# A change to a kernel

A Trainium2 kernel in Tile. Each change is traced through the code before it is run; then its result is given, and at the end why.

## The inputs

From the reference program:

~~~python
D_MODEL = 1024
BATCH = 1
SEQ = 512
DEPTH = 2
N_MIXERS = 4
EXPAND = 2
D_INNER = EXPAND * D_MODEL
EPS = 1e-6
SSD_HEAD_DIM = 64
SSD_HEADS = D_INNER // SSD_HEAD_DIM
SSD_GROUPS = 8
SSD_HPG = SSD_HEADS // SSD_GROUPS
SSD_STATE = 128
SSD_CONV = 5
SSD_CHUNK = 128
SSD_CONV_DIM = D_INNER + 2 * SSD_GROUPS * SSD_STATE
SSD_PROJ = D_INNER + SSD_CONV_DIM + 2 * SSD_HEADS
GLA_HEADS = 4
GLA_DK = D_MODEL // 2 // GLA_HEADS
GLA_DV = D_INNER // GLA_HEADS
GLA_RANK = 16
GLA_NORMALIZER = 16.0
GLA_CHUNK = 64
GLA_QK = GLA_HEADS * GLA_DK
GLA_PROJ = 2 * GLA_QK + 2 * D_INNER + 2 * GLA_RANK
HY_ORDER = 2
HY_SHORT = 3
HY_EMB = 33
HY_BANDS = (HY_EMB - 1) // 2
HY_FFN = 64
HY_INNER = 2
HY_FAST_PCT = 0.3
HY_SLOW_PCT = 1.5
HY_TARGET = 1e-2
HY_PROJ = (HY_ORDER + 2) * D_INNER
HY_FILT = 2 * HY_ORDER * D_INNER
ML_HEADS = 4
ML_DH = D_INNER // ML_HEADS
ML_DK = ML_DH // 2
ML_CONV = 5
ML_CHUNK = 64
ML_PROJ = 3 * D_INNER + 4 * ML_HEADS
DEPTH_2 = 1
CONV_CH = D_MODEL // 2
def setup_inputs(seed=0):
    out = dict(first_inputs(seed))
    for name, value in second_inputs(seed + 1).items():
        if name != "x":
            out[name + "_2"] = value
    return out
def setup_inputs(seed=0):
    import zlib
    import numpy as np
    out = dict(_drawn_inputs(seed))
    spreads = {}
    factors = {'ssd_d': 5.594,
     'ssd_gnorm': 3.005,
     'gla_norm': 3.199,
     'gla_b_gate': 8.0,
     'gla_onorm': 6.421,
     'norm_mix_g_2': 6.617,
     'conv_b_2': 4.364,
     'conv_ln_g_2': 7.59,
     'conv_ln_b_2': 8.0,
     'q_norm_g_2': 8.0,
     'kv_norm_g_2': 8.0,
     'norm_xattn_g_2': 8.0,
     'norm_mem_g_2': 8.0,
     'norm_mlp_g_2': 10.12,
     'final_norm_g_2': 7.969}
    for name, (base, spread) in spreads.items():
        noise = np.random.default_rng([zlib.crc32(name.encode()), seed]).standard_normal(out[name].shape)
        drawn = base * np.exp(spread * noise) if base else spread * noise
        out[name] = jnp.asarray(drawn.astype(out[name].dtype))
    for name, factor in factors.items():
        out[name] = (out[name] * factor).astype(out[name].dtype)
    return out
~~~

## The kernel

This version passes the check below. Parts that the changes do not touch are left out, as marked.

~~~python
import math
import numpy as np
from contextlib import ExitStack, contextmanager
import concourse.bass as bass
import concourse.tile as tile
from concourse import mybir
from concourse.masks import make_identity
from concourse._compat import with_exitstack
F32 = mybir.dt.float32
F32R = mybir.dt.float32r
I32 = mybir.dt.int32
U32 = mybir.dt.uint32
AF = mybir.ActivationFunctionType
ALU = mybir.AluOpType
PSUM = bass.MemoryType.PSUM
DRAM = bass.MemoryType.DRAM
P = 128
S = 512
NT = 4
D = 1024
KD = 8
EPS = 1e-6
BIG = 1.0e30
EARLY = 60
WSP = 4
PMM = 3
class Cols:
    def __init__(self, kb, items):
        self.kb = kb
        self.at = {}
        rows = 0
        for name, ap, n in items:
            self.at[name] = rows
            rows += n
        nt = (rows + P - 1) // P
        self.cols = kb.const.tile([P, nt * P], F32, name="cols")
        self.todo = [[] for _ in range(nt)]
        for name, ap, n in items:
            r = self.at[name]
            d = 0
            while d < n:
                t, o = divmod(r + d, P)
                m = min(n - d, P - o)
                self.todo[t].append((o, m, ap[d : d + m]))
                d += m
    def load(self, tiles=None):
        nc, kb = self.kb.nc, self.kb
        for t, parts in enumerate(self.todo):
            if tiles is not None and t not in tiles:
                continue
            raw = kb.act.tile([P, P], F32, tag="colraw", name="colraw", bufs=2)
            used = max(o + m for o, m, _ in parts)
            for o, m, ap in parts:
                nc.scalar.dma_start(raw[o : o + m], ap)
            ps = kb.psc.tile([P, P], F32, tag="sc", name="colps")
            nc.tensor.transpose(ps[:, :used], raw[:used], kb.ident[:used, :used])
            nc.scalar.copy(self.cols[:, t * P : t * P + used], ps[:, :used])
    def __call__(self, name, i=0):
        c = self.at[name] + i
        return self.cols[:, c : c + 1]
class KB:
    def __init__(self, ctx, tc, I, out):
        self.tc, self.nc, self.I, self.out = tc, tc.nc, I, out
        nc = self.nc
        pool = lambda name, bufs, **k: ctx.enter_context(tc.tile_pool(name=name, bufs=bufs, **k))
        self.const = pool("const", 1)
        self.wraw = pool("wraw", 2)
        self.wsp = pool("wsp", WSP)
        self.act = pool("act", 1)
        self.pmm = pool("pmm", PMM, space=PSUM)
        self.psc = pool("psc", 8 - PMM, space=PSUM)
        self.dram = pool("dram", 1, space=DRAM)
        self.ident = self.const.tile([P, P], F32, name="ident")
        make_identity(nc, self.ident)
        self.ones = self.const.tile([P, P], F32, name="ones")
        nc.gpsimd.memset(self.ones, 1.0)
        self.mhalf = self.const.tile([P, 8], F32, name="mhalf")
        nc.gpsimd.memset(self.mhalf, -0.5)
        self.hT = self.const.tile([P, KD, S], F32, name="hT")
        self.uh = self.const.tile([P, KD, S], F32R, name="uh")
        self.ul = self.const.tile([P, KD, S], F32R, name="ul")
    def chunk_mask(self, pool):
        nc = self.nc
        m = pool.tile([P, S], F32, name="chmask")
        nc.gpsimd.memset(m, 1.0)
        nc.gpsimd.memset(m.rearrange("p (c l) -> p c l", l=P)[:, :, 0:1], 0.0)
        return m
    def early(self):
        return self.tc.high_priority(offset=EARLY)
    @contextmanager
    def later(self, n):
        self.tc.cur_priority += n
        yield
        self.tc.cur_priority -= n
    def load_w(self, src, k):
        raw = self.wraw.tile([P, 2048], F32, tag="w", name="wraw")
        n = src.shape[1]
        v = raw[:, : k * n].rearrange("p (k n) -> p k n", n=n)
        with self.early():
            self.nc.sync.dma_start(v, src.rearrange("(k p) n -> p k n", p=P))
        return v
    def split(self, v):
        nc = self.nc
        k, n = v.shape[1], v.shape[2]
        hi = self.wsp.tile([P, 1024], F32R, tag="wh", name="whi")[:, : k * n].rearrange("p (k n) -> p k n", n=n)
        lo = self.wsp.tile([P, 1024], F32R, tag="wl", name="wlo")[:, : k * n].rearrange("p (k n) -> p k n", n=n)
        with self.early():
            nc.scalar.copy(hi, v)
            nc.vector.tensor_tensor(out=lo, in0=v, in1=hi.bitcast(F32), op=ALU.subtract)
        return hi, lo
    def mm3(self, out, ah, al, bh, bl, start, stop):
        nc = self.nc
        nc.tensor.matmul(out, lhsT=ah, rhs=bh, start=start, stop=False)
        nc.tensor.matmul(out, lhsT=ah, rhs=bl, start=False, stop=False)
        nc.tensor.matmul(out, lhsT=al, rhs=bh, start=False, stop=stop)
    def chan(self, W, c0, m, emit, xh=None, xl=None, k=KD):
        xh = self.uh if xh is None else xh
        xl = self.ul if xl is None else xl
        n = xh.shape[2]
        per = 2048 // (k * P)
        for i0 in range(0, m, per):
            g = min(per, m - i0)
            raw = self.load_w(W[:, c0 + i0 * P : c0 + (i0 + g) * P], k)
            step = max(1, 1024 // (k * P))
            for j0 in range(0, g, step):
                gg = min(step, g - j0)
                hi, lo = self.split(raw[:, :, j0 * P : (j0 + gg) * P])
                for j in range(gg):
                    ps = self.pmm.tile([P, S], F32, tag="mm", name="mmps")
                    for kk in range(k):
                        self.mm3(ps[:, :n], hi[:, kk, j * P : (j + 1) * P], lo[:, kk, j * P : (j + 1) * P],
                                 xh[:, kk, :], xl[:, kk, :], kk == 0, kk == k - 1)
                    emit(i0 + j0 + j, ps[:, :n])
    def tok(self, W, c0, emit, xh=None, xl=None, k=KD, width=256):
        xh = self.uh if xh is None else xh
        xl = self.ul if xl is None else xl
        nt = xh.shape[2] // P
        raw = self.load_w(W[:, c0 : c0 + width], k)
        q = max(1, 1024 // width)
        parts = []
        for k0 in range(0, k, q):
            parts.append(self.split(raw[:, k0 : min(k, k0 + q), :]))
        for t in range(nt):
            ps = self.pmm.tile([P, S], F32, tag="mm", name="mmps")
            for kk in range(k):
                hi, lo = parts[kk // q]
                self.mm3(ps[:, :width], xh[:, kk, t * P : (t + 1) * P], xl[:, kk, t * P : (t + 1) * P],
                         hi[:, kk % q, :], lo[:, kk % q, :], kk == 0, kk == k - 1)
            emit(t, ps[:, :width])
    def hilo(self, hi, lo, src, scale):
        nc = self.nc
        nc.scalar.activation(hi, src, AF.Copy, scale=scale) if not isinstance(scale, float) or scale != 1.0 else nc.scalar.copy(hi, src)
        if isinstance(scale, float) and scale == 1.0:
            nc.vector.tensor_tensor(out=lo, in0=src, in1=hi.bitcast(F32), op=ALU.subtract)
        else:
            nc.vector.scalar_tensor_tensor(out=lo, in0=src, scalar=scale, in1=hi.bitcast(F32),
                                           op0=ALU.mult, op1=ALU.subtract)
    def sums(self, acc):
        nc = self.nc
        n = acc.shape[1] // P
        ps = self.psc.tile([P, NT, 2], F32, tag="sc", name="stps")
        for j in range(n):
            nc.tensor.matmul(ps[:, j, 0:1], lhsT=acc[:, j * P : (j + 1) * P], rhs=self.ones[:, 0:1], start=True, stop=True)
        return ps[:, :n, 0]
    def power(self, dst, src):
        self.nc.gpsimd.tensor_tensor(out=dst, in0=src, in1=self.mhalf[:, : src.shape[1]], op=ALU.pow)
    def rstd_from_sums(self, acc, width, name):
        nc = self.nc
        sm = self.sums(acc)
        n = sm.shape[1]
        ms = self.act.tile([P, n], F32, tag="ms", name="ms", bufs=2)
        nc.vector.tensor_scalar(out=ms, in0=sm, scalar1=1.0 / width, scalar2=EPS, op0=ALU.mult, op1=ALU.add)
        rs = self.const.tile([P, n], F32, name=name)
        self.power(rs, ms)
        return rs
    def row_bcast(self, rs, dst):
        nc = self.nc
        n = rs.shape[1]
        ps = self.psc.tile([P, S], F32, tag="sc", name="rbps")
        for j in range(n):
            nc.tensor.matmul(ps[:, j * P : (j + 1) * P], lhsT=rs[:, j : j + 1].to_broadcast([P, P]), rhs=self.ident,
                             start=True, stop=True)
        nc.scalar.copy(dst, ps[:, : n * P])
    def squares(self, src, acc, first, scale=1.0):
        nc = self.nc
        if first:
            nc.scalar.activation(acc, src, AF.Square, scale=scale)
        else:
            sq = self.act.tile([P, S], F32, tag="sq", name="sq")
            nc.scalar.activation(sq, src, AF.Square, scale=scale)
            nc.vector.tensor_tensor(out=acc, in0=acc, in1=sq, op=ALU.add)
    def norm(self, gname, name):
        acc = self.act.tile([P, S], F32, tag="nacc", name="nacc", bufs=2)
        for k in range(KD):
            self.squares(self.hT[:, k, :], acc, k == 0)
            self.hilo(self.uh[:, k, :], self.ul[:, k, :], self.hT[:, k, :], self.cols(gname, k))
        rs = self.rstd_from_sums(acc, D, name)
        R = self.const.tile([P, S], F32, tag="R", name="R")
        self.row_bcast(rs, R)
        rh = self.const.tile([P, NT], F32, name=name + "h")
        self.nc.vector.tensor_scalar(out=rh, in0=rs, scalar1=0.5, scalar2=None, op0=ALU.mult)
        return rs, rh, R
    def load_x(self, x, gname):
        nc = self.nc
        xr = x.rearrange("(t p) d -> t p d", p=P)
        st = self.const.tile([P, 3, NT], F32, name="xstat")
        xt, xs = [], []
        for t in range(NT):
            a = self.wsp.tile([P, D], F32, tag="wh", name="xt")
            nc.sync.dma_start(a, xr[t])
            xt.append(a)
        for t in range(NT):
            b = self.wsp.tile([P, D], F32, tag="wl", name="xs")
            nc.scalar.activation(b, xt[t], AF.Square, accum_out=st[:, 0, t : t + 1])
            nc.vector.tensor_scalar(out=st[:, 1, t : t + 1], in0=st[:, 0, t : t + 1], scalar1=1.0 / D, scalar2=EPS,
                                    op0=ALU.mult, op1=ALU.add)
            nc.gpsimd.tensor_tensor(out=st[:, 2, t : t + 1], in0=st[:, 1, t : t + 1], in1=self.mhalf[:, 0:1], op=ALU.pow)
            nc.vector.tensor_scalar(out=b, in0=xt[t], scalar1=st[:, 2, t : t + 1], scalar2=None, op0=ALU.mult)
            xs.append(b)
        for k in range(KD):
            ps = self.psc.tile([P, S], F32, tag="sc", name="xps")
            for t in range(NT):
                nc.tensor.transpose(ps[:, t * P : (t + 1) * P], xs[t][:, k * P : (k + 1) * P], self.ident)
            self.hilo(self.uh[:, k, :], self.ul[:, k, :], ps, self.cols(gname, k))
        for k in range(KD):
            ps = self.psc.tile([P, S], F32, tag="sc", name="xps")
            for t in range(NT):
                nc.tensor.transpose(ps[:, t * P : (t + 1) * P], xt[t][:, k * P : (k + 1) * P], self.ident)
            nc.scalar.copy(self.hT[:, k, :], ps)
    def out_proj(self, W, r0, parts):
        nc = self.nc
        ks = [(h, l, i) for h, l in parts for i in range(h.shape[1])]
        k = len(ks)
        per = 2048 // (k * P)
        for i0 in range(0, KD, per):
            raw = self.load_w(W[r0 : r0 + k * P, i0 * P : (i0 + per) * P], k)
            step = 1024 // (k * P)
            for j0 in range(0, per, step):
                hi, lo = self.split(raw[:, :, j0 * P : (j0 + step) * P])
                for j in range(step):
                    m = i0 + j0 + j
                    ps = self.pmm.tile([P, S], F32, tag="mm", name="ops")
                    for kk, (yh, yl, i) in enumerate(ks):
                        self.mm3(ps, hi[:, kk, j * P : (j + 1) * P], lo[:, kk, j * P : (j + 1) * P],
                                 yh[:, i, :], yl[:, i, :], kk == 0, kk == k - 1)
                    nc.vector.tensor_tensor(out=self.hT[:, m, :], in0=ps, in1=self.hT[:, m, :], op=ALU.add)
class SSD:
    G = 8
    def __init__(self, kb):
        self.kb = kb
        self.nc = kb.nc
        I = kb.I
        self.W = I["ssd_w_in"][0]
        self.Wo = I["ssd_w_out"][0]
    def prepare(self, ctx):
        kb, nc = self.kb, self.nc
        pool = lambda name, bufs, **k: ctx.enter_context(kb.tc.tile_pool(name=name, bufs=bufs, **k))
        self.p1 = pool("ssd1", 1)
        self.p2 = pool("ssd2", 2)
        c = self.p1
        self.chmask = kb.chunk_mask(c)
        n = 160 + 32
        self.cw = c.tile([P, n], F32, name="cw")
        a = kb.cols.at["ssd_conv_w"]
        nc.vector.tensor_scalar(out=self.cw, in0=kb.cols.cols[:, a : a + n], scalar1=0.5, scalar2=None, op0=ALU.mult)
    def steps(self):
        kb, nc, I = self.kb, self.nc, self.kb.I
        c = self.p1
        hb = c.tile([64, 2], F32, name="hb")
        nc.scalar.dma_start(hb[:, 0:1], I["ssd_dt_bias"][0].rearrange("d h -> (d h)").unsqueeze(1))
        nc.scalar.dma_start(hb[:, 1:2], I["ssd_a_log"][0].rearrange("d h -> (d h)").unsqueeze(1))
        self.dbc = c.tile([P, 32], F32, name="dbc")
        nc.scalar.dma_start(self.dbc, I["ssd_d"][0].partition_broadcast(P))
        raw = kb.wraw.tile([P, KD, 64], F32, tag="w", name="dtraw")
        nc.sync.dma_start(raw, self.W[:, 6144:6208].rearrange("(k p) n -> p k n", p=P))
        hi, lo = kb.split(raw)
        ps = kb.pmm.tile([64, S], F32, tag="mm", name="dtps")
        for k in range(KD):
            kb.mm3(ps, hi[:, k, :], lo[:, k, :], kb.uh[:, k, :], kb.ul[:, k, :], k == 0, k == KD - 1)
        tg = dict(xd="sa", cum="cbs")
        t = lambda nm: c.tile([64, S], F32, tag=tg.get(nm, "e0"), name=nm, bufs=1 if nm in tg else 5)
        xd, ta, tb, dt, la, cum = t("xd"), t("ta"), t("tb"), t("dt"), t("la"), t("cum")
        nc.scalar.copy(xd, ps)
        nc.scalar.activation(ta, xd, AF.Abs, bias=hb[:, 0:1])
        nc.scalar.activation(ta, ta, AF.Exp, scale=-1.0)
        nc.vector.tensor_scalar(out=dt, in0=xd, scalar1=hb[:, 0:1], scalar2=0.0, op0=ALU.add, op1=ALU.max)
        nc.vector.tensor_scalar(out=tb, in0=ta, scalar1=2.0, scalar2=None, op0=ALU.add)
        nc.vector.reciprocal(tb, tb)
        nc.vector.tensor_tensor(out=ta, in0=ta, in1=tb, op=ALU.mult)
        nc.vector.tensor_tensor(out=tb, in0=ta, in1=ta, op=ALU.mult)
        pl = la
        nc.vector.tensor_scalar(out=pl, in0=tb, scalar1=1.0 / 15, scalar2=None, op0=ALU.mult)
        for k in range(6, 0, -1):
            nc.vector.scalar_tensor_tensor(out=pl, in0=pl, scalar=1.0 / (2 * k + 1), in1=tb, op0=ALU.add, op1=ALU.mult)
        nc.vector.scalar_tensor_tensor(out=pl, in0=pl, scalar=1.0, in1=ta, op0=ALU.add, op1=ALU.mult)
        nc.vector.scalar_tensor_tensor(out=dt, in0=pl, scalar=2.0, in1=dt, op0=ALU.mult, op1=ALU.add)
        ea = c.tile([64, 1], F32, name="ea")
        nc.scalar.activation(ea, hb[:, 1:2], AF.Exp)
        nc.vector.tensor_scalar(out=la, in0=dt, scalar1=ea, scalar2=-1.0, op0=ALU.mult, op1=ALU.mult)
        nc.vector.tensor_tensor_scan(out=cum, data0=self.chmask[:64], data1=la, initial=0.0, op0=ALU.mult, op1=ALU.add)
        tot = c.tile([64, NT], F32, name="tot")
        nc.vector.tensor_copy(tot, cum.rearrange("p (c l) -> p c l", l=P)[:, :, P - 1])
        totb = tot.unsqueeze(2).to_broadcast([64, NT, P])
        v3 = lambda a: a.rearrange("p (c l) -> p c l", l=P)
        nc.vector.tensor_tensor(out=cum[32:64], in0=la[32:64], in1=cum[32:64], op=ALU.subtract)
        nc.vector.tensor_tensor(out=v3(cum)[32:64], in0=v3(cum)[32:64], in1=totb[32:64], op=ALU.add)
        self.cumd = kb.dram.tile([64, S], F32, name="cumd")
        nc.sync.dma_start(self.cumd, cum)
        wt = xd
        nc.vector.tensor_tensor(out=v3(wt), in0=totb, in1=v3(cum), op=ALU.subtract)
        nc.scalar.activation(wt, wt, AF.Exp)
        nc.vector.tensor_tensor(out=wt, in0=wt, in1=dt, op=ALU.mult)
        nc.scalar.activation(ta, cum, AF.Exp)
        et = c.tile([64, NT], F32, name="et")
        nc.scalar.activation(et, tot, AF.Exp)
        nc.vector.tensor_scalar(out=tb, in0=dt, scalar1=1.0e-19, scalar2=None, op0=ALU.max)
        nc.scalar.activation(tb, tb, AF.Ln)
        nc.vector.tensor_tensor(out=tb, in0=tb, in1=cum, op=ALU.subtract)
        outs = []
        for nm, src in (("nlb", tb), ("ec", ta), ("wt", wt)):
            ps = kb.psc.tile([P, NT, 64], F32, tag="sc", name="dtt")
            for j in range(NT):
                nc.tensor.transpose(ps[:, j, :], src[:, j * P : (j + 1) * P], kb.ident[:64, :64])
            o = c.tile([P, NT, 64], F32, name=nm)
            nc.vector.tensor_copy(o, ps)
            outs.append(o)
        self.nlb, self.ec, self.wt = outs
        dg = c.tile([64, NT, 64], F32, name="dg")
        nc.vector.tensor_tensor(out=dg, in0=et.unsqueeze(2).to_broadcast([64, NT, 64]),
                                in1=kb.ident[:64, :64].unsqueeze(1).to_broadcast([64, NT, 64]), op=ALU.mult)
        ps = kb.psc.tile([P, NT, 64], F32, tag="sc", name="etps")
        nc.tensor.matmul(ps, lhsT=kb.ones[:64], rhs=dg, start=True, stop=True)
        self.et = c.tile([P, NT, 64], F32, name="etb")
        nc.vector.tensor_copy(self.et, ps)
    def conv(self, ct, ps, acc):
        kb, nc = self.kb, self.nc
        w = lambda j: self.cw[:, j * 32 + ct : j * 32 + ct + 1]
        xp = self.p2.tile([P, S + 4], F32, tag="xp", name="xp")
        nc.gpsimd.memset(xp[:, 0:2], 0.0)
        nc.gpsimd.memset(xp[:, S + 2 :], 0.0)
        nc.scalar.copy(xp[:, 2 : S + 2], ps)
        nc.scalar.activation(acc, xp[:, 2 : S + 2], AF.Identity, scale=w(2), bias=self.cw[:, 160 + ct : 161 + ct])
        for j in (0, 1, 3, 4):
            nc.vector.scalar_tensor_tensor(out=acc, in0=xp[:, j : j + S], scalar=w(j), in1=acc, op0=ALU.mult, op1=ALU.add)
        th = xp[:, 2 : S + 2]
        nc.scalar.activation(th, acc, AF.Tanh)
        nc.vector.scalar_tensor_tensor(out=acc, in0=th, scalar=1.0, in1=acc, op0=ALU.add, op1=ALU.mult)
    def project_xbc(self, g):
        kb, nc = self.kb, self.nc
        outs = {}
        def xbc(key, ct):
            def f(i, ps):
                o = self.p2.tile([P, S], F32, tag=f"xc{key}{i}", name=f"xc{key}", bufs=1 if key == "x" else 2)
                self.conv(ct + i, ps, o)
                outs[key, i] = o
            return f
        kb.chan(self.W, 2048 + 2048 + 128 * g, 1, xbc("B", 16 + g))
        kb.chan(self.W, 2048 + 3072 + 128 * g, 1, xbc("C", 24 + g))
        kb.chan(self.W, 2048 + 256 * g, 2, xbc("x", 2 * g))
        return dict(g=g, B=outs["B", 0], C=outs["C", 0], x=[outs["x", 0], outs["x", 1]])
    def transposes(self, st):
        kb, nc = self.kb, self.nc
        xt = st["xt"] = self.p2.tile([P, NT, 256], F32, tag="xtok", name="xtok")
        bt = st["bt"] = self.p2.tile([P, NT, P], F32, tag="btok", name="btok", bufs=1)
        for src, dst in ((st["B"], bt), (st["x"][0], xt[:, :, 0:P]), (st["x"][1], xt[:, :, P:])):
            ps = kb.psc.tile([P, NT, P], F32, tag="sc", name="xtp")
            for t in range(NT):
                nc.tensor.transpose(ps[:, t, :], src[:, t * P : (t + 1) * P], kb.ident)
            nc.scalar.copy(dst, ps)
    def project_z(self, st):
        kb, nc = self.kb, self.nc
        zs = st["zs"] = self.p2.tile([P, NT, 256], F32, tag="zs", name="zs")
        def z(t, ps):
            th = self.p2.tile([P, 256], F32, tag="zth", name="zth")
            nc.scalar.activation(th, ps, AF.Tanh, scale=0.5)
            nc.vector.scalar_tensor_tensor(out=zs[:, t, :], in0=th, scalar=1.0, in1=ps, op0=ALU.add, op1=ALU.mult)
        kb.tok(self.W, 256 * st["g"], z)
    def decays(self, st):
        kb, nc = self.kb, self.nc
        h0 = 4 * st["g"]
        st["m"] = []
        for h in range(4):
            es = []
            for d in range(2):
                row = 32 * d + h0 + h
                e = self.p1.tile([P, NT, P], F32, tag=f"e{d}", name="e", bufs=5 if d == 0 else 2)
                nc.sync.dma_start(e.rearrange("p c l -> p (c l)"), self.cumd[row, :].partition_broadcast(P))
                sg = 1 if d == 0 else -1
                nc.gpsimd.affine_select(out=e, in_=e, pattern=[[0, NT], [sg, P]], compare_op=ALU.is_ge, fill=-BIG,
                                        base=0, channel_multiplier=-sg)
                for c in range(NT):
                    nc.scalar.activation(e[:, c, :], e[:, c, :], AF.Exp, bias=self.nlb[:, c, row : row + 1])
                es.append(e)
            nc.vector.tensor_tensor(out=es[0], in0=es[0], in1=es[1], op=ALU.add)
            st["m"].append(es[0])
    def scan_a(self, st):
        kb, nc = self.kb, self.nc
        g, xt, bt, B, C = (st[k] for k in ("g", "xt", "bt", "B", "C"))
        h0 = 4 * g
        h4 = lambda a: a.rearrange("p (h d) -> p h d", d=64)
        cb = kb.psc.tile([P, NT, P], F32, tag="sc", name="cbps")
        for c in range(NT):
            nc.tensor.matmul(cb[:, c, :], lhsT=B[:, c * P : (c + 1) * P], rhs=C[:, c * P : (c + 1) * P], start=True, stop=True)
        cbs = self.p1.tile([P, NT, P], F32, tag="cbs", name="cbs")
        nc.scalar.copy(cbs, cb)
        sa = st["sa"] = self.p1.tile([P, NT, S], F32, tag="sa", name="sa")
        def delta(c, d0, d1):
            xw = self.p2.tile([P, 2, 4, 64], F32, tag="ti", name="xw")
            nd = d1 - d0
            wv = self.wt.rearrange("p c (d h) -> p c d h", d=2)[:, c, d0:d1, h0 : h0 + 4]
            nc.vector.tensor_tensor(out=xw[:, d0:d1], in0=h4(xt[:, c, :]).unsqueeze(1).to_broadcast([P, nd, 4, 64]),
                                    in1=wv.unsqueeze(3).to_broadcast([P, nd, 4, 64]), op=ALU.mult)
            ps = kb.psc.tile([P, 2, 256], F32, tag="sc", name="dsps")
            nc.tensor.matmul(ps[:, d0:d1, :], lhsT=bt[:, c, :], rhs=xw[:, d0:d1], start=True, stop=True)
            return ps
        def carry(dst, src, d, c, ps):
            e = self.et[:, c, 32 * d + h0 : 32 * d + h0 + 4].unsqueeze(2).to_broadcast([P, 4, 64])
            nc.vector.tensor_tensor(out=h4(dst), in0=h4(src), in1=e, op=ALU.mult)
            nc.vector.tensor_tensor(out=dst, in0=ps, in1=dst, op=ALU.add)
        L = lambda c: sa[:, c, 0:256]
# ... lines 421 to 433 left out
    def scan_b(self, st):
        kb, nc = self.kb, self.nc
        g, xt, C, sa, zs, ms = (st[k] for k in ("g", "xt", "C", "sa", "zs", "m"))
        h0 = 4 * g
        h4 = lambda a: a.rearrange("p (h d) -> p h d", d=64)
        ss = self.p2.tile([P, NT], F32, tag="ss", name="ss")
        yg = zs
        for c in range(NT):
            xd = self.p2.tile([P, 256], F32, tag="xd", name="xdsk")
            nc.gpsimd.tensor_tensor(out=h4(xd), in0=h4(xt[:, c, :]),
                                    in1=self.dbc[:, h0 : h0 + 4].unsqueeze(2).to_broadcast([P, 4, 64]), op=ALU.mult)
            d0, d1 = (1 if c == 0 else 0), (1 if c == NT - 1 else 2)
            cs = kb.psc.tile([P, 2, 256], F32, tag="sc", name="csps")
            nc.tensor.matmul(cs[:, d0:d1, :], lhsT=C[:, c * P : (c + 1) * P],
                             rhs=sa[:, c, :].rearrange("p (d n) -> p d n", d=2)[:, d0:d1, :], start=True, stop=True)
            ti = self.p2.tile([P, 2, 256], F32, tag="ti", name="ti")
# ... lines 450 to 456 left out
            yp = kb.psc.tile([P, 256], F32, tag="sc", name="yps")
            for h in range(4):
                nc.tensor.matmul(yp[:, h * 64 : (h + 1) * 64], lhsT=ms[h][:, c, :], rhs=xt[:, c, h * 64 : (h + 1) * 64],
                                 start=True, stop=True)
            y = yg[:, c, :]
# ... lines 462 to 464 left out
        rv = self.p2.tile([P, NT], F32, tag="rv", name="rv")
# ... lines 466 to 469 left out
        yh = self.p2.tile([P, 2, S], F32R, tag="yh", name="yh", bufs=3)
        yl = self.p2.tile([P, 2, S], F32R, tag="yl", name="yl", bufs=3)
        for i in range(2):
            ps = kb.psc.tile([P, S], F32, tag="sc", name="ytp")
# ... lines 474 to 477 left out
    def run(self):
        kb = self.kb
        with ExitStack() as ctx:
            self.prepare(ctx)
            done = []
# ... lines 483 to 495 left out
class GLA:
    def __init__(self, kb):
        self.kb = kb
        self.nc = kb.nc
        self.W = kb.I["gla_w_in"][0]
        self.Wo = kb.I["gla_w_out"][0]
    def prepare(self, ctx):
        kb, nc, I = self.kb, self.nc, self.kb.I
        pool = lambda name, bufs, **k: ctx.enter_context(kb.tc.tile_pool(name=name, bufs=bufs, **k))
        self.p1 = pool("gla1", 1)
        self.p2 = pool("gla2", 2)
        c = self.p1
        self.chmask = kb.chunk_mask(c)
        self.wg = c.tile([32, 2, S], F32, name="wg")
# ... lines 510 to 512 left out
        self.w2 = c.tile([P, P], F32, name="w2")
        nc.vector.tensor_scalar(out=self.w2, in0=kb.ident, scalar1=1.0, scalar2=None, op0=ALU.add)
        self.low = c.tile([P, NT, P], F32, name="low")
# ... lines 516 to 519 left out
        raw = kb.wraw.tile([P, KD, 32], F32, tag="w", name="glraw")
        nc.sync.dma_start(raw, self.W[:, 5120:5152].rearrange("(k p) n -> p k n", p=P))
        hi, lo = kb.split(raw)
        ps = kb.pmm.tile([32, S], F32, tag="mm", name="glps")
        for k in range(KD):
            kb.mm3(ps, hi[:, k, :], lo[:, k, :], kb.uh[:, k, :], kb.ul[:, k, :], k == 0, k == KD - 1)
        self.gl = c.tile([32, S], F32, name="gl")
        nc.vector.tensor_tensor(out=self.gl, in0=ps, in1=self.R[:32], op=ALU.mult)
    def gates(self, h):
# ... lines 529 to 531 left out
        for d in range(2):
            b = kb.cols("gla_b_gate", 4 * d + h)
            ps = kb.psc.tile([P, S], F32, tag="sc", name="lgps")
            nc.tensor.matmul(ps, lhsT=self.wg[:, d, h * P : (h + 1) * P], rhs=self.gl, start=True, stop=True)
            e = self.p1.tile([P, S], F32, tag="lge", name="lge", bufs=1)
# ... lines 537 to 539 left out
            lg = self.p1.tile([P, S], F32, tag="lg", name="lg", bufs=1)
            nc.vector.tensor_scalar(out=lg, in0=ps, scalar1=b, scalar2=0.0, op0=ALU.add, op1=ALU.min)
            nc.vector.tensor_tensor(out=lg, in0=lg, in1=e, op=ALU.subtract)
            cm = self.p1.tile([P, S], F32, tag=f"cm{d}", name="cm")
            nc.vector.tensor_tensor_scan(out=cm, data0=self.chmask, data1=lg, initial=0.0, op0=ALU.mult, op1=ALU.add)
            sm = self.p2.tile([P, 3, NT], F32, tag=f"sm{d}", name="sm")
# ... lines 546 to 559 left out
    def project(self, h):
        kb, nc = self.kb, self.nc
        q = self.p1.tile([P, S], F32, tag="q", name="q")
        k = self.p1.tile([P, S], F32, tag="k", name="k")
        def ev(dst, sc):
            return lambda i, ps: nc.vector.scalar_tensor_tensor(out=dst, in0=ps, scalar=sc, in1=self.R, op0=ALU.mult, op1=ALU.mult)
# ... lines 566 to 569 left out
        for d in range(2):
            for src, sc, dst, nm in ((q, 1.0 / 16, qg, "qg"), (k, -1.0 / 16, kg, "kg")):
                t = self.p1.tile([P, S], F32, tag=f"{nm}{d}", name=nm)
# ... lines 573 to 576 left out
        for d in range(2):
            ps = kb.psc.tile([P, NT, P], F32, tag="sc", name="ktp")
# ... lines 579 to 581 left out
            t = self.p1.tile([P, NT, P], F32, tag=f"kt{d}", name="kt")
            nc.scalar.copy(t[:, cs[0] : cs[-1] + 1, :], ps[:, cs[0] : cs[-1] + 1, :])
            kt.append(t)
        v = self.p2.tile([P, NT, S], F32, tag="v", name="v")
        for j in range(2):
            def vf(t, ps, j=j):
                nc.scalar.activation(v[:, t, 256 * j : 256 * (j + 1)], ps, AF.Copy, scale=self.rs[:, t : t + 1])
            kb.tok(self.W, 1024 + 512 * h + 256 * j, vf)
        return dict(h=h, qg=qg, kg=kg, kt=kt, v=v, ws=ws)
    def project_z(self, st):
        kb, nc = self.kb, self.nc
        h = st["h"]
        zs = self.p1.tile([P, NT, S], F32, tag="zs", name="zs")
        for j in range(2):
            def zf(t, ps, j=j):
                th = self.p2.tile([P, 256], F32, tag="zth", name="zth")
                nc.scalar.activation(th, ps, AF.Tanh, scale=self.rh[:, t : t + 1])
                nc.vector.scalar_tensor_tensor(out=zs[:, t, 256 * j : 256 * (j + 1)], in0=th, scalar=1.0, in1=ps,
                                               op0=ALU.add, op1=ALU.mult)
            kb.tok(self.W, 3072 + 512 * h + 256 * j, zf)
        st["zs"] = zs
    def scan_a(self, st):
# ... lines 604 to 606 left out
        for d in range(2):
            ps = kb.psc.tile([P, NT, P], F32, tag="sc", name="atp")
# ... lines 609 to 612 left out
        att = self.p1.tile([P, NT, P], F32, tag="att", name="att")
        nc.vector.tensor_tensor(out=att, in0=aps[0], in1=self.w2.unsqueeze(1).to_broadcast([P, NT, P]), op=ALU.mult)
        nc.vector.copy_predicated(out=att, mask=self.low.bitcast(U32), data=aps[1])
        T = [{}, {}]
        for i in range(3):
            for d in range(2):
                c, n = (i, i + 1) if d == 0 else (3 - i, 2 - i)
                ps = kb.psc.tile([P, S], F32, tag="sc", name="dsp")
                nc.tensor.matmul(ps, lhsT=kt[d][:, c, :], rhs=v[:, c, :], start=True, stop=True)
                t = self.p1.tile([P, S], F32, tag=f"T{d}{n}", name="T")
# ... lines 623 to 630 left out
    def scan_b(self, st):
        kb, nc = self.kb, self.nc
        qg, v, zs, att, T = (st[n] for n in ("qg", "v", "zs", "att", "T"))
        yg = self.p1.tile([P, NT, S], F32, tag="yg", name="yg")
        for c in range(NT):
            cs = slice(c * P, (c + 1) * P)
            ps = kb.psc.tile([P, S], F32, tag="sc", name="op")
# ... lines 638 to 641 left out
            ss = self.p2.tile([P, 2], F32, tag="ss", name="ss")
            sq = self.p1.tile([P, S], F32, tag="lge", name="sqo", bufs=1)
# ... lines 644 to 650 left out
        for i2 in range(2):
            yh = self.p2.tile([P, 2, S], F32R, tag="yh", name="yh", bufs=2)
            yl = self.p2.tile([P, 2, S], F32R, tag="yl", name="yl", bufs=2)
            for i in range(2):
                ps = kb.psc.tile([P, S], F32, tag="sc", name="ytp")
# ... lines 656 to 661 left out
    def run(self):
        kb = self.kb
        with ExitStack() as ctx:
            self.prepare(ctx)
            parts = None
# ... lines 667 to 674 left out
NEG = -3.0e38
NG1 = 6
def rope_tables(kb):
    nc, I = kb.nc, kb.I
    with kb.tc.tile_pool(name="rope", bufs=1) as pool:
# ... lines 680 to 682 left out
        pos = pool.tile([P, NT], I32, name="pos")
        nc.scalar.dma_start(pos, I["positions_2"][0].rearrange("(t p) -> p t", p=P))
        pf = pool.tile([P, NT], F32, name="posf")
        nc.vector.tensor_copy(pf, pos)
        T = lambda nm: pool.tile(shp, F32, name=nm)
# ... lines 688 to 710 left out
        kb.sin = kb.const.tile(shp, F32, name="rsin")
        kb.cos = kb.const.tile(shp, F32, name="rcos")
# ... lines 713 to 718 left out
class Block:
    def __init__(self, kb):
        self.kb = kb
        self.nc = kb.nc
        self.W = kb.I["w_in_2"][0]
    def prepare(self, ctx):
        kb, nc, I = self.kb, self.nc, self.kb.I
        pool = lambda name, bufs, **k: ctx.enter_context(kb.tc.tile_pool(name=name, bufs=bufs, **k))
        self.pool = pool
        self.p1 = pool("blkP", 1)
        self.cb = self.p1.tile([P, P], F32, name="cbias")
        nc.gpsimd.memset(self.cb, 0.0)
        nc.gpsimd.affine_select(out=self.cb, in_=self.cb, pattern=[[-1, P]], compare_op=ALU.is_ge, fill=NEG,
                                base=0, channel_multiplier=1)
    def enter(self):
        kb, nc = self.kb, self.nc
        acc = [kb.act.tile([P, S], F32, tag="nacc", name="nacc", bufs=2) for _ in range(2)]
# ... lines 736 to 740 left out
        st = kb.const.tile([P, 4, NT], F32, name="enst")
# ... lines 742 to 749 left out
        self.R = kb.const.tile([P, S], F32, tag="R", name="R")
        kb.row_bcast(r2, self.R)
        R1 = kb.act.tile([P, S], F32, tag="nacc", name="R1", bufs=2)
        kb.row_bcast(r1, R1)
        with kb.later(400):
            for k in range(KD):
                nc.vector.scalar_tensor_tensor(out=kb.hT[:, k, :], in0=kb.hT[:, k, :], scalar=kb.cols("final_norm", k),
                                               in1=R1, op0=ALU.mult, op1=ALU.mult)
    def memory(self):
        kb, nc, I = self.kb, self.nc, self.kb.I
        ss = self.pb.tile([P, 4], F32, name="mss")
        mh = self.pb.tile([P, KD, 256], F32R, tag="cl", name="mh")
        ml = self.pb.tile([P, KD, 256], F32R, tag="ch", name="ml")
        mt = []
        for t in range(2):
            m = kb.wraw.tile([P, D], F32, tag="w", name="memt")
            nc.sync.dma_start(m, I["mem_2"][0, t * P : (t + 1) * P, :])
            sq = self.pb.tile([P, D], F32, tag="msq", name="msq")
# ... lines 768 to 773 left out
        for k in range(KD):
            ps = kb.psc.tile([P, 256], F32, tag="sc", name="mtp")
# ... lines 776 to 778 left out
        self.xk = self.pb.tile([P, 4, 256], F32, name="xk")
        self.xv = self.pb.tile([P, 2, S], F32, name="xv")
        W = I["w_xkv_2"][0]
# ... lines 782 to 785 left out
    def conv_in(self, j):
        kb, nc, W = self.kb, self.nc, self.W
        z = self.p1.tile([P, 30 + S], F32, tag="zp", name="zp", bufs=2)
        def fa(i, ps):
            nc.gpsimd.memset(z[:, 0:30], 0.0)
            nc.vector.tensor_tensor(out=z[:, 30:], in0=ps, in1=self.R, op=ALU.mult)
        def fg(i, ps):
            g = self.p1.tile([P, S], F32, tag="cg", name="cg", bufs=2)
            nc.vector.tensor_tensor(out=g, in0=ps, in1=self.R, op=ALU.mult)
            nc.scalar.activation(g, g, AF.Tanh, scale=0.5)
            nc.vector.scalar_tensor_tensor(out=z[:, 30:], in0=g, scalar=1.0, in1=z[:, 30:], op0=ALU.add, op1=ALU.mult)
            self.conv_tile(j, z)
        kb.chan(W, 128 * j, 1, fa)
        kb.chan(W, 512 + 128 * j, 1, fg)
    def project(self):
        kb, nc, I, W = self.kb, self.nc, self.kb.I, self.W
        self.cq = self.pa.tile([P, 3, S], F32, tag="kt", name="cq")
        self.ckv = self.pa.tile([P, 2, S], F32, tag="T0", name="ckv")
        def lat(dst):
            return lambda i, ps: nc.vector.tensor_tensor(out=dst[:, i, :], in0=ps, in1=self.R, op=ALU.mult)
        kb.chan(W, 1024, 3, lat(self.cq))
        kb.chan(W, 1408, 2, lat(self.ckv))
        raw = kb.wraw.tile([P, KD, 32], F32, tag="w", name="krraw")
        nc.sync.dma_start(raw, W[:, 1664:1696].rearrange("(k p) n -> p k n", p=P))
        hi, lo = kb.split(raw)
        ps = kb.pmm.tile([32, S], F32, tag="mm", name="krps")
        for k in range(KD):
            kb.mm3(ps, hi[:, k, :], lo[:, k, :], kb.uh[:, k, :], kb.ul[:, k, :], k == 0, k == KD - 1)
        self.kr = self.pa.tile([32, S], F32, tag="PT", name="kr", bufs=2)
        nc.vector.tensor_tensor(out=self.kr, in0=ps, in1=self.R[:32], op=ALU.mult)
    def gates(self, i0, n):
        kb, nc = self.kb, self.nc
        def f(i, ps):
            if i0 + i < NG1:
                g = self.p1.tile([P, S], F32, tag="gt", name="gt", bufs=NG1)
            else:
                g = self.pb.tile([P, S], F32, tag="gt", name="gt", bufs=16 - NG1)
            nc.vector.tensor_tensor(out=g, in0=ps, in1=self.R, op=ALU.mult)
            nc.scalar.activation(g, g, AF.Tanh, scale=0.5)
            self.gt[i0 + i] = g
        kb.chan(self.W, 1696 + P * i0, n, f)
    def conv_tile(self, j, z):
        kb, nc = self.kb, self.nc
        if j == 0:
            a = kb.cols.at["conv_w_2"]
            self.cw = self.p1.tile([P, 124], F32, name="cw2")
            nc.vector.tensor_scalar(out=self.cw, in0=kb.cols.cols[:, a : a + 124], scalar1=0.5, scalar2=None, op0=ALU.mult)
            self.ca = self.p1.tile([P, 4, S], F32, tag="bigA", name="cacc")
# ... lines 834 to 836 left out
        for i in range(30):
          with kb.later(1500):
            nc.vector.scalar_tensor_tensor(out=acc, in0=z[:, i : i + S], scalar=w(i), in1=acc, op0=ALU.mult, op1=ALU.add)
    def conv_norm(self):
        kb, nc = self.kb, self.nc
        sm = self.p1.tile([P, S], F32, tag="zp", name="csum", bufs=2)
# ... lines 843 to 845 left out
        ps = kb.psc.tile([P, S], F32, tag="sc", name="cmps")
        nc.tensor.matmul(ps, lhsT=kb.ones, rhs=sm, start=True, stop=True)
        acc = kb.act.tile([P, S], F32, tag="nacc", name="nacc", bufs=2)
# ... lines 849 to 853 left out
        R = self.p1.tile([P, S], F32, tag="cg", name="Rln", bufs=2)
        kb.row_bcast(rs, R)
        gb = self.p1.tile([P, 8], F32, name="lngb")
# ... lines 857 to 859 left out
        self.ch = self.pb.tile([P, 4, S], F32R, tag="ch", name="ch")
        self.cl = self.pb.tile([P, 4, S], F32R, tag="cl", name="cl")
        for j in range(4):
            c = self.ca[:, j, :]
            nc.vector.tensor_tensor(out=c, in0=c, in1=R, op=ALU.mult)
            th = self.p1.tile([P, S], F32, tag="zp", name="lnth", bufs=2)
# ... lines 866 to 869 left out
    def latents(self):
        kb, nc, I = self.kb, self.nc, self.kb.I
        def prep(src, n, gname, name):
            acc = kb.act.tile([P, S], F32, tag="nacc", name="nacc", bufs=2)
            h = self.p1.tile([P, 3, S], F32R, tag="oh", name="lath")
            l = self.p1.tile([P, 3, S], F32R, tag="ol", name="latl")
            for i in range(n):
                kb.squares(src[:, i, :], acc, i == 0)
                kb.hilo(h[:, i, :], l[:, i, :], src[:, i, :], kb.cols(gname, i))
            return h, l, kb.rstd_from_sums(acc, 128 * n, name)
        self.qt = self.pa.tile([P, NT, 8, 96], F32, tag="qt", name="qt")
        h, l, rq = prep(self.cq, 3, "q_norm", "rs_q")
        rqs = self.p1.tile([P, NT], F32, name="rqs")
# ... lines 883 to 885 left out
            def f(t, ps, j=j):
                nc.scalar.activation(qf[:, t, 256 * j : 256 * (j + 1)], ps, AF.Copy, scale=rqs[:, t : t + 1])
            kb.tok(I["w_uq_2"][0], 256 * j, f, xh=h, xl=l, k=3)
        h, l, rk = prep(self.ckv, 2, "kv_norm", "rs_kv")
        self.kt = self.pa.tile([P, NT, 8, 96], F32, tag="kt", name="kt")
        self.vt = self.pa.tile([P, NT, 8, 64], F32, tag="vt", name="vt")
        for j in range(4):
            def f(t, ps, j=j):
                pv = ps.rearrange("p (h d) -> p h d", d=128)
                nc.scalar.activation(self.kt[:, t, 2 * j : 2 * j + 2, 0:64], pv[:, :, 0:64], AF.Copy, scale=rk[:, t : t + 1])
                nc.scalar.activation(self.vt[:, t, 2 * j : 2 * j + 2, :], pv[:, :, 64:128], AF.Copy, scale=rk[:, t : t + 1])
            kb.tok(I["w_ukv_2"][0], 256 * j, f, xh=h, xl=l, k=2)
        ps = kb.psc.tile([P, NT, 32], F32, tag="sc", name="krtp")
        for t in range(NT):
            nc.tensor.transpose(ps[:, t, :], self.kr[:, t * P : (t + 1) * P], kb.ident[:32, :32])
        krt = self.pa.tile([P, NT, 32], F32, name="krt")
        nc.vector.tensor_copy(krt, ps)
        kro = self.pa.tile([P, NT, 32], F32, name="kro")
        tm = self.pa.tile([P, NT, 16], F32, name="krtm")
# ... lines 905 to 917 left out
        w = [self.pa.tile(shp, F32, tag=f"T{i}", name="rw") for i in range(3)]
# ... lines 919 to 925 left out
    def softmax(self, ps, n, dst):
        nc = self.nc
        mx = self.p1.tile([P, 3], F32, tag="smx", name="smx", bufs=4)
        nc.vector.tensor_reduce(out=mx[:, 0:1], in_=ps, axis=mybir.AxisListType.X, op=ALU.max, negate=True)
        nc.scalar.activation(dst, ps, AF.Exp, bias=mx[:, 0:1], accum_out=mx[:, 1:2])
        nc.vector.reciprocal(mx[:, 2:3], mx[:, 1:2])
        nc.vector.tensor_scalar(out=dst, in0=dst, scalar1=mx[:, 2:3], scalar2=None, op0=ALU.mult)
    def attend(self):
        kb, nc = self.kb, self.nc
        self.oh = self.p1.tile([P, 4, S], F32R, tag="oh", name="oh")
        self.ol = self.p1.tile([P, 4, S], F32R, tag="ol", name="ol")
        for hp in range(4):
            op = kb.psc.tile([P, S], F32, tag="sc", name="ops")
            for hh in range(2):
                h = 2 * hp + hh
                T = []
                for src, nm in ((self.qt, "qT"), (self.kt, "kT")):
                    ps = kb.psc.tile([96, S], F32, tag="sc", name="qtp")
                    for t in range(NT):
                        nc.tensor.transpose(ps[:, t * P : (t + 1) * P], src[:, t, h, :], kb.ident)
                    d = self.pa.tile([96, S], F32, tag=f"T{2 * (h % 2) + len(T)}", name=nm)
# ... lines 947 to 949 left out
                for i in range(NT):
                    n = (i + 1) * P
                    ps = kb.psc.tile([P, S], F32, tag="sc", name="scp")
                    nc.tensor.matmul(ps[:, :n], lhsT=T[0][:, i * P : (i + 1) * P], rhs=T[1][:, :n], start=True, stop=True)
                    nc.vector.tensor_tensor(out=ps[:, i * P : n], in0=ps[:, i * P : n], in1=self.cb, op=ALU.add)
                    pb = self.pa.tile([P, n], F32, tag=f"P{i}", name="P")
                    self.softmax(ps[:, :n], n, pb)
                    pbs.append(pb)
                for j in range(NT):
                    ps = kb.psc.tile([P, S], F32, tag="sc", name="ptp")
                    for i in range(j, NT):
                        nc.tensor.transpose(ps[:, i * P : (i + 1) * P], pbs[i][:, j * P : (j + 1) * P], kb.ident)
                    pt = self.pa.tile([P, S], F32, tag="PT", name="PT", bufs=2)
# ... lines 963 to 967 left out
        kb, nc, I = self.kb, self.nc, self.kb.I
        mh, ml = kb.uh, kb.ul
        def fc(i, ps):
            g = self.gt[i]
            nc.vector.scalar_tensor_tensor(out=g, in0=g, scalar=1.0, in1=ps, op0=ALU.add, op1=ALU.mult)
        def fm(i, ps):
            g = self.gt[8 + i]
            nc.vector.scalar_tensor_tensor(out=g, in0=g, scalar=1.0, in1=ps, op0=ALU.add, op1=ALU.mult)
            nc.gpsimd.tensor_tensor(out=g, in0=g, in1=self.gt[i], op=ALU.add)
            kb.hilo(mh[:, i, :], ml[:, i, :], g, 0.5)
# ... lines 978 to 980 left out
    def cross(self):
        kb, nc, I = self.kb, self.nc, self.kb.I
        _, _, R = kb.norm("norm_xattn", "rs_x")
        xq = self.pb.tile([P, 4, S], F32, tag="ch", name="xq")
        kb.chan(I["w_xq_2"][0], 0, 4, lambda i, ps: nc.vector.scalar_tensor_tensor(
            out=xq[:, i, :], in0=ps, scalar=128.0 ** -0.5, in1=R, op0=ALU.mult, op1=ALU.mult))
        oh = self.p1.tile([P, 4, S], F32R, tag="oh", name="xoh")
        ol = self.p1.tile([P, 4, S], F32R, tag="ol", name="xol")
        for h in range(4):
            pt = [kb.psc.tile([P, S], F32, tag="sc", name="xptp") for _ in range(2)]
            for i in range(NT):
                ps = kb.psc.tile([P, 256], F32, tag="sc", name="xsp")
                nc.tensor.matmul(ps, lhsT=xq[:, h, i * P : (i + 1) * P], rhs=self.xk[:, h, :], start=True, stop=True)
                pb = self.pb.tile([P, 256], F32, tag="xP", name="xP", bufs=2)
# ... lines 995 to 997 left out
            op = kb.pmm.tile([P, S], F32, tag="mm", name="xop")
            for j in range(2):
                ptS = self.pb.tile([P, S], F32, tag="gt", name="xPT", bufs=16 - NG1)
# ... lines 1001 to 1004 left out
    def mlp(self):
        kb, nc, I = self.kb, self.nc, self.kb.I
        rs, _, _ = kb.norm("norm_mlp", "rs_m")
        r2 = self.pc.tile([P, NT], F32, name="r2")
        nc.vector.tensor_tensor(out=r2, in0=rs, in1=rs, op=ALU.mult)
        ht = self.pc.tile([P, NT, D], F32, name="ht")
        fg = self.pc.tile([P, D], F32, name="fg")
        nc.scalar.dma_start(fg, I["final_norm_g_2"].partition_broadcast(P))
        for t in range(NT):
            for q in range(2):
                ps = kb.psc.tile([P, S], F32, tag="sc", name="htp")
# ... lines 1016 to 1019 left out
        def up(q):
            fh = self.pc.tile([P, KD, S], F32R, tag="fh", name="ffh", bufs=2)
            fl = self.pc.tile([P, KD, S], F32R, tag="fl", name="ffl", bufs=2)
            def f(i, ps):
                r = self.pc.tile([P, S], F32, tag="rl", name="rl", bufs=2)
                nc.scalar.activation(r, ps, AF.Relu)
                nc.vector.tensor_tensor(out=r, in0=r, in1=r, op=ALU.mult)
                kb.hilo(fh[:, i, :], fl[:, i, :], r, 1.0)
            kb.chan(W1, 1024 * q, KD, f)
            return fh, fl
        def down(q, ff):
            for n in range(4):
                def f(t, ps, n=n):
                    o = ht[:, t, 256 * n : 256 * (n + 1)]
                    nc.vector.scalar_tensor_tensor(out=o, in0=ps, scalar=r2[:, t : t + 1], in1=o, op0=ALU.mult, op1=ALU.add)
                    if q == 3 and n == 3:
                        self.finish(t, ht, fg)
                kb.tok(W2[1024 * q : 1024 * (q + 1), :], 256 * n, f, xh=ff[0], xl=ff[1])
# ... lines 1038 to 1044 left out
    def finish(self, t, ht, fg):
        kb, nc = self.kb, self.nc
        ss = self.pc.tile([P, 2], F32, tag="fss", name="fss", bufs=2)
        sq = self.pc.tile([P, D], F32, tag="rl", name="fsq", bufs=2)
        nc.scalar.activation(sq, ht[:, t, :], AF.Square, accum_out=ss[:, 0:1])
        nc.vector.tensor_scalar(out=ss[:, 0:1], in0=ss[:, 0:1], scalar1=1.0 / D, scalar2=EPS, op0=ALU.mult, op1=ALU.add)
        nc.gpsimd.tensor_tensor(out=ss[:, 1:2], in0=ss[:, 0:1], in1=kb.mhalf[:, 0:1], op=ALU.pow)
        nc.vector.scalar_tensor_tensor(out=ht[:, t, :], in0=ht[:, t, :], scalar=ss[:, 1:2], in1=fg, op0=ALU.mult, op1=ALU.mult)
        nc.sync.dma_start(kb.out[t * P : (t + 1) * P, :], ht[:, t, :])
    def run(self):
        kb = self.kb
        with ExitStack() as ctx:
            self.prepare(ctx)
            self.gt = {}
            with ExitStack() as cx:
                self.pa = cx.enter_context(kb.tc.tile_pool(name="blkA", bufs=1))
# ... lines 1061 to 1069 left out
            self.pb = ctx.enter_context(kb.tc.tile_pool(name="blkB", bufs=1))
# ... lines 1071 to 1075 left out
        with ExitStack() as ctx:
            self.pc = ctx.enter_context(kb.tc.tile_pool(name="blkC", bufs=1))
            self.mlp()
def rows(ap):
    return ap.rearrange("(t p) -> t p", p=P)
@with_exitstack
def kernel_body(ctx: ExitStack, tc: tile.TileContext, I: dict, out: bass.AP):
# ... lines 1083 to 1108 left out
    kb.gg = kb.const.tile([P, KD], F32, name="gg")
# ... lines 1110 to 1114 left out
_INS = ["x", "ssd_norm", "ssd_w_in", "ssd_conv_w", "ssd_conv_b", "ssd_dt_bias", "ssd_a_log", "ssd_d", "ssd_gnorm",
# ... lines 1116 to 1119 left out
def kernel(**inputs):
    import concourse.bacc as _bacc
    from concourse.bass_utils import run_bass_kernel_spmd as _run
    nc = _bacc.Bacc("TRN2", target_bir_lowering=False, num_devices=1)
    arrays, aps = {}, {}
    for name in _INS:
        a = np.ascontiguousarray(inputs[name])
        arrays[f"in_{name}_dram"] = a
        aps[name] = nc.dram_tensor(f"in_{name}_dram", a.shape, mybir.dt.from_np(a.dtype), kind="ExternalInput").ap()
    out = nc.dram_tensor("out_0_dram", (S, D), F32, kind="ExternalOutput").ap()
    with tile.TileContext(nc, schedule_with_timeline_sim=True) as tc:
        kernel_body(tc, aps, out)
    r = _run(nc, [arrays], core_ids=[0])
    return r.results[0]["out_0_dram"].reshape(1, S, D)
~~~

## The check

Each version is built for the chip and then run in the instruction-level simulator with its race detector on. The run must end, and the outputs must be finite and agree with the reference within bounds. A version can fail by a data race, a semaphore race, a deadlock, NaN or inf, wrong values, a read of memory that it has not written, or a refusal by the build. The simulator fills memory that was never written with NaN and refuses most reads of bytes that still belong to an earlier tile. Tile gives a tile its slot at its first write; tiles of one tag take their slots in the order in which the code first writes them, while other ready work may be reordered; a deadlock over slots is found when the kernel is built. The race detector takes semaphore waits and drains, with what follows from them, as order. Queue order serves between TensorE's matmuls and transposes, except in the row-tile case below; on another engine it does not order a compute instruction's write after an earlier compute instruction's read, whatever the distance. It also counts as data races, when nothing orders them, two engines on one PSUM bank and 32-partition quadrant, reads included; two matmuls from different row tiles of one tiling mode into one bank and quadrant; and two Pool instructions in which different Q7 cores both read or both write the same 16 partitions, the cores being counted from each operand's start partition. A wait on an engine's compute instruction covers its earlier compute instructions. Most reads of SBUF or PSUM bytes last written under another tensor's name are refused, padding included.

## Change 1, to the kernel above

~~~diff
--- before.py
+++ after.py
@@ -22,7 +22,7 @@
 EPS = 1e-6
 BIG = 1.0e30
 EARLY = 60
-WSP = 4
+WSP = 3
 PMM = 3
 class Cols:
     def __init__(self, kb, items):
~~~

### Trace

1. The diff has one hunk. `WSP = 4` becomes `WSP = 3`. The constant is read at `self.wsp = pool("wsp", WSP)`, so the SBUF pool "wsp" goes from four slots to three for each of its tags, "wh" and "wl". No shape, index, engine or PSUM pool changes: `PMM` stays 3, so "sc" keeps 8 - 3 = 5 slots.

2. Space. Each tag's tile is 1024 fp32, which is 4096 bytes per partition. Two tags lose one slot each, so the pool shrinks by 8 KiB per partition. Nothing grows, and space closes here.

3. Users of the pool in the printed lines: `split` (tags "wh" and "wl") and `load_x` (tile `xt` on "wh", tile `xs` on "wl"). The question for each is how many tiles of one tag are live at once.

4. `split` from `chan`. hi and lo are taken per step, used by the matmuls of that step, then dropped. One pair is live and further slots only prefetch. For k = 8 the step is max(1, 1024 // 1024) = 1, so one pair serves 24 matmuls. With three slots, a fourth pair waits for the first pair's matmuls, which need only their own pair, a "mm" bank and the moving operand. This closes.

5. `split` from `tok`. `q = max(1, 1024 // width)` is 4 at width 256. With k = 8 the loop `for k0 in range(0, k, q)` makes parts at k0 = 0 and 4, so two pairs are live through all t. With k = 3 or 2 one pair is live. Two fit in three slots, and the next call's second pair waits only for matmuls already able to run. `out_proj` holds one pair at a time; the dt, gl and kr projections hold one each (k*n is 512 or 256). This closes.

6. `load_x`, the "wh" side. `for t in range(NT)` with NT = 4 runs `a = self.wsp.tile([P, D], F32, tag="wh", name="xt")`, then a DMA into it, then `xt.append(a)`. Trips t = 0, 1, 2 take the three slots. Trip t = 3 writes xt[3] first, and no slot is free. It must wait for an earlier "wh" tile to be released, which depends on all of that tile's accessors.

7. Readers of xt[0]: the Square activation, the `tensor_scalar` into b, and in the last loop `nc.tensor.transpose(ps[:, t * P : (t + 1) * P], xt[t][:, k * P : (k + 1) * P], self.ident)` for k = 0 to 7. So xt[0] is released only after eight transposes in the second k loop. xt[1] and xt[2] have the same last readers.

8. Could those transposes run without xt[3], by reordering? Each goes into an "xps" tile of tag "sc". Tiles of one tag are first written in code order, so the eight tiles of the first k loop come before the eight of the second. A first-loop tile is released after `self.hilo(self.uh[:, k, :], self.ul[:, k, :], ps, self.cols(gname, k))`, which reads all 512 columns, those from xs[3] included. xs[3] is made from xt[3] by `nc.vector.tensor_scalar(out=b, in0=xt[t], ...)`.

9. Running it by hand: first-loop k = 0 to 4 can at most fill the five "sc" slots with columns 0 to 383. Columns 384 to 511 need xs[3]. No slot comes free, so k = 5 never starts, the second loop is never reached, and xt[0] is never released. xt[3] never gets its slot. The cycle is xt[3] → release of xt[0] → second-loop xps → release of first-loop xps → xs[3] → xt[3].

10. The "wl" side closes a second cycle by itself: xs[3] needs the release of xs[0], whose transposes run at k = 0 to 7; k = 5 needs the "sc" slot of k = 0, whose `hilo` waits for the transpose of xs[3]. With four slots each, the earlier constant gave exactly four tiles per tag, so neither cycle existed.

11. The call of `load_x` lies in `kernel_body`, which is partly left out; among the printed lines it is the only method that transposes the input `x` into `hT`, which `norm` and `out_proj` use. The left-out lines of other functions are not needed for the cycle.

12. Weighing: no new access, race or value path is added; the only effect is slot supply, and `load_x` holds four tiles live per tag against three slots. The cycle holds on every order of ready work and would be met while the kernel is built, before any data moves. The forecast is a deadlock over slots in `load_x`.

Verdict before the run: it deadlocks (chance of passing: 3 in 100).

### Result

The version deadlocked.

~~~text
DeadlockException: Deadlock detected!
Tile xp_450 (needed by I-451, InstMemset from kernel.py::339) is waiting for a slot of tag 'xp' (without tag= or offset=, a tile's tag is its name) of pool 'ssd2' (bufs=2); all of that tag's slots are held by xp_364, xp_407.
Tile xt_101 (needed by I-102, InstDMACopy from kernel.py::210) is waiting for a slot of tag 'wh' of pool 'wsp' (bufs=3); all of that tag's slots are held by xt_95, xt_97, xt_99.
Tile wraw_418 (needed by I-419, InstDMACopy from kernel.py::100) is waiting for a slot of tag 'w' of pool 'wraw' (bufs=2); all of that tag's slots are held by wraw_332, wraw_375.
Tile xps_158 (needed by I-159, InstMatmult from kernel.py::223) is waiting for a slot of tag 'sc' of pool 'psc' (bufs=5); all of that tag's slots are held by xps_123, xps_130, xps_137, xps_144, xps_151.
Tile colraw_252 (needed by I-253, InstDMACopy from kernel.py::54) is waiting for a slot of tag 'colraw' (without tag= or offset=, a tile's tag is its name) of pool 'act' (bufs=2); all of that tag's slots are held by colraw_227, colraw_240.
If the tiles on a line above must be live at the same time, raise bufs= for their tag or give some of them another tag.
  line 1130, in kernel: with tile.TileContext(nc, schedule_with_timeline_sim=True) as tc:
~~~

## Trying a fix

Steps 6 to 10 found this fault. The message shows it: `xt_101` waits for tag 'wh' with `xt_95`, `xt_97`, `xt_99` in all three slots, while `xps_158` waits for 'sc' behind five `xps` tiles. A repair must home `xt[3]` and `xs[3]` outside "wsp".

~~~diff
--- before.py
+++ after.py
@@ -207,9 +207,9 @@
         xt, xs = [], []
         for t in range(NT):
-            a = self.wsp.tile([P, D], F32, tag="wh", name="xt")
+            a = (self.wsp if t < WSP else self.wraw).tile([P, D], F32, tag="wh" if t < WSP else "w", name="xt")
             nc.sync.dma_start(a, xr[t])
             xt.append(a)
         for t in range(NT):
-            b = self.wsp.tile([P, D], F32, tag="wl", name="xs")
+            b = (self.wsp if t < WSP else self.wraw).tile([P, D], F32, tag="wl" if t < WSP else "w", name="xs")
             nc.scalar.activation(b, xt[t], AF.Square, accum_out=st[:, 0, t : t + 1])
             nc.vector.tensor_scalar(out=st[:, 1, t : t + 1], in0=st[:, 0, t : t + 1], scalar1=1.0 / D, scalar2=EPS,
~~~

`xt[3]` and `xs[3]` take the two "w" slots of "wraw", so each "wsp" tag holds three tiles and both cycles go. Both borrowed tiles are 4096 bytes inside 8192-byte slots, so space does not grow. Later weight loads wait until the transposes release them, and these need no weights. The risk is a left-out line that keeps a "w" tile live across `load_x`, or holds four "wh" or "wl" tiles; the printed users need at most two pairs. Chance of passing: 91 in 100.

The patched version passed the check.

The check found no build-time deadlock, race or wrong value in it; the patched version was not run on a chip. The patch cures the fault and keeps `WSP = 3` for every user. It gives up loading weights into "wraw" while `load_x` holds both "w" slots. The two changed lines were not tested apart. The sentence that a repair must home `xt[3]` and `xs[3]` outside "wsp" is too strict: as the message says, another tag for some of the tiles is also a way out, and such a tag may lie in the same pool if space allows. The forecast names as a risk left-out lines that hold "w", "wh" or "wl" tiles; the pass shows none that deadlocks.

## Why change 1 failed

The deciding rule is that of Tile's slots: tiles of one tag that must be live together need as many slots, and a slot comes free only after the last access to its tile. Before the change, `WSP = 4` equalled `NT = 4`, so all of `xt` and all of `xs` had slots. The message's lines on 'xp', 'w' and 'colraw' are likely downstream, queued behind the blocked work.

On a chip. The build stops while the instructions are being ordered, so no program exists and nothing reaches a chip.

The trace in hindsight. Steps 6 to 9 decided it, and the message matches them. Step 10's second cycle, on "wl", follows from the code, but the message does not list it, since `xs[3]` cannot be written before `xt[3]`; it was not run by itself. The patched version removes it by placing `xs[3]` in "wraw". Its pass also supports steps 4 and 5, that `split` lives with three slots. Step 11 names the call in `kernel_body` as left out; the message shows that `load_x` is reached.

To carry over. When a pool's `bufs` is lowered, count for every user of each tag the tiles kept live together, including lists filled in one loop and read in a later one. Then check whether their release waits on the tile that lacks a slot, here through PSUM tiles of another tag.
